# A change to a kernel

A Trainium2 kernel in raw Bass. Each change is traced through the code before it is run; then its result is given, and at the end why.

## The inputs

From the reference program:

~~~python
D_MODEL = 2048
BATCH = 1
SEQ = 256
DEPTH = 1
HEAD_DIM = 128
N_HEADS = 4
BRANCH_WIDTH = N_HEADS * HEAD_DIM
N_BRANCHES = 4
DIFF_DIM = HEAD_DIM // 2
IDX_HEADS = 16
IDX_DIM = 64
TOPK_MAX = 256
DILATED_CONFIGS = ((128, 1), (512, 4), (2048, 16))
N_BUCKETS = 32
MAX_DISTANCE = 2048
BLOCK_Q = 128
RMS_EPS = 1e-6
N_BIAS_HEADS = 3 * N_HEADS
QKV_COLS = 3 * BRANCH_WIDTH
IN_SIZES = (N_BRANCHES * BRANCH_WIDTH, N_BRANCHES * D_MODEL, QKV_COLS, IDX_HEADS * IDX_DIM,
            IDX_DIM, IDX_HEADS, QKV_COLS, N_HEADS, QKV_COLS, QKV_COLS)
IN_OFFSETS = tuple(int(o) for o in np.cumsum(IN_SIZES)[:-1])
N_IN = int(sum(IN_SIZES))
MIX_WIDTH = D_MODEL
GROUP_WIDTH = MIX_WIDTH // 4
N_HEADS_PER_MIXER = GROUP_WIDTH // HEAD_DIM
CHUNK = 128
SHORT_CONV = 3
CONFORMER_CONV = 31
POOL_WINDOWS = (2, 4, 8, 16)
POOL_GROUP = GROUP_WIDTH // len(POOL_WINDOWS)
D_FF = ((8 * D_MODEL // 3 + 255) // 256) * 256
PLE_DIM = 256
EPS = 1e-6
A_COLS = 2 * GROUP_WIDTH
def setup_inputs(seed=0):
    out = dict(first_inputs(seed))
    for name, value in second_inputs(seed + 1).items():
        if name != "x":
            out[name + "_2"] = value
    return out
def setup_inputs(seed=0):
    import zlib
    import numpy as np
    out = dict(_drawn_inputs(seed))
    spreads = {}
    factors = {'diff_lk1': 5.892,
     'diff_lq2': 6.225,
     'diff_subln_w': 3.534,
     'sgu_ln_g_2': 6.134,
     'sgu_ln_b_2': 33.152,
     'sgu_b_2': 4.474,
     'cf_conv_b_2': 5.005,
     'cf_ln_g_2': 3.726,
     'cf_ln_b_2': 8.0,
     'norm_ple_g_2': 34.9,
     'pool_scale_2': 3.158,
     'norm_ffn_g_2': 3.449}
    for name, (base, spread) in spreads.items():
        noise = np.random.default_rng([zlib.crc32(name.encode()), seed]).standard_normal(out[name].shape)
        drawn = base * np.exp(spread * noise) if base else spread * noise
        out[name] = jnp.asarray(drawn.astype(out[name].dtype))
    for name, factor in factors.items():
        out[name] = (out[name] * factor).astype(out[name].dtype)
    return out
~~~

## The kernel

This version passes the check below. Parts that the changes do not touch are left out, as marked.

~~~python
from contextlib import ExitStack
import numpy as np
import concourse.bass as bass
from concourse import mybir
F32 = mybir.dt.float32
F32R = mybir.dt.float32r
I32 = mybir.dt.int32
ACT = mybir.ActivationFunctionType
ALU = mybir.AluOpType
AX = mybir.AxisListType
NEG = -1.0e30
TAKEN = -3.0e38
# ... lines 13 to 28 left out
def flat(ap):
    return ap.rearrange("p a b -> p (a b)")
# ... lines 31 to 34 left out
        self.number, self.name, self.kind, self.W, self.cols, self.parts = number, name, kind, W, cols, parts
        self.first, self.last = first, first + len(parts) - 1
# ... lines 37 to 39 left out
        self.freed = self.crossed = 0
# ... lines 41 to 52 left out
def plan(A):
# ... lines 54 to 109 left out
    def down(js, turn):
# ... lines 111 to 139 left out
    freed, crossed = {True: 0, False: 0}, 0
    for g in groups:
        freed[g.by_act] += g.kind != "S"
        g.freed = freed[g.by_act]
# ... lines 144 to 149 left out
def fills(units):
    def first(name):
# ... lines 152 to 169 left out
        after, slot = free.pop(0)
# ... lines 171 to 194 left out
def build_hybrid(nc, A, C, out, scratch):
    with ExitStack() as ctx:
        def sem(name):
            return ctx.enter_context(nc.semaphore(name))
        def sb(name, shape, dt=F32, where=None):
            return (where or ctx).enter_context(nc.sbuf_tensor(name, shape, dt))
        hi = [sb(f"hi{i}", [128, UNIT], F32R) for i in range(H)]
        raw, lo = [], []
        for i in range(R):
# ... lines 204 to 209 stand in the diff
        for b in range(4):
            with ExitStack() as here:
                sb(f"below raw in Y{b}", [128, b * UNIT], F32, here) if b else None
                in_raw = sb(f"raw in Y{b}", [128, UNIT], F32, here)
            with ExitStack() as here:
                sb(f"below lo in Y{b}", [128, b * UNIT], F32, here) if b else None
# ... lines 216 to 221 stand in the diff
        VC = sb("VC", [128, 93])
# ... lines 223 to 225 left out
        sb("to 64 bytes", [128, 19])
# ... lines 227 to 237 left out
        with ExitStack() as p1:
# ... lines 239 to 242 left out
            YN = sb("YN", [128, 2, 512], F32, p1)
# ... lines 244 to 253 left out
        with ExitStack() as p1:
            GSFH = sb("GSFH", [128, 4, 4, 128], F32R, p1)
            GSFL = sb("GSFL", [128, 4, 4, 128], F32R, p1)
            GCG = sb("GCG", [128, 1024], F32, p1)
# ... lines 258 to 270 left out
        M, THG = [M0[:, :], M1[:, :], M2[:, :], M3[:, :]], [THG0[:, :], THG1[:, :]]
        with ExitStack() as p2:
            sb("below X", [128, 8192], F32, p2)
            X = sb("X", [128, 2, 2048], F32, p2)
            FW = sb("FW", [128, 2048], F32, p2)
        with ExitStack() as p3:
# ... lines 277 to 280 left out
            B = sb("B", [128, 4, 1024], F32, p3)
# ... lines 282 to 285 left out
            SW = sb("SW", [128, 4, 128], F32, p3)
# ... lines 287 to 290 left out
        with ExitStack() as p4:
            S1B = sb("S1B", [128, 512], F32, p4)
            SU3 = sb("SU3", [128, 512], F32, p4)
            CG = sb("CG", [128, 1024], F32, p4)
            THF = sb("THF", [128, 1024], F32, p4)
            HB = sb("HB", [128, 2, 512], F32, p4)
# ... lines 297 to 301 left out
            PP = sb("PP", [128, 2, 256], F32, p4)
# ... lines 303 to 323 left out
        psB = ctx.enter_context(nc.psum_tensor("psB", [128, 2, 1024], F32))
# ... lines 325 to 333 left out
        SUB, lam, pr, s2 = small(1), small(1), small(2), small(2)
# ... lines 335 to 345 left out
        hi_made, lo_made, unit_done = sem("hi_made"), sem("lo_made"), sem("unit_done")
# ... lines 347 to 349 left out
        bank_act, bank_dve, crossed = sem("bank_act"), sem("bank_dve"), sem("crossed")
# ... lines 351 to 367 left out
        flip_turned, flip_high, flip_low = sem("flip_turned"), sem("flip_high"), sem("flip_low")
        branch_added, fw_landed = sem("branch_added"), sem("fw_landed")
        xr_landed = [sem(f"xr_landed{i}") for i in range(4)]
        ss1_made, h_made, ss2_made, ss3_made, ss4_made, ss5_made = [sem(n) for n in (
# ... lines 372 to 378 stand in the diff
        gelu_sq, gelu_in, gelu_th = sem("gelu_sq"), sem("gelu_in"), sem("gelu_th")
# ... lines 380 to 382 left out
        mix_high, mix_low, short_taps = sem("mix_high"), sem("mix_low"), sem("short_taps")
        ffn_scales, p_landed, p_turned, ph_made, pt_made = [sem(n) for n in (
            "ffn_scales", "p_landed", "p_turned", "ph_made", "pt_made")]
        form_made, sf_sum, sf_high, sf_low = [sem(n) for n in ("form_made", "sf_sum", "sf_high", "sf_low")]
        squares_turned, squares_moved = sem("squares_turned"), sem("squares_moved")
        sum_copied, gate_made, up_made, gates_ready = [sem(n) for n in ("sum_copied", "gate_made", "up_made", "gates_ready")]
        fg_tanh, ple_scale, ple_tanh, ple_sum, fg_landed = [sem(n) for n in (
            "fg_tanh", "ple_scale", "ple_tanh", "ple_sum", "fg_landed")]
        half_done, r5_made, scaled_act, scaled_dve, out_stored = [sem(n) for n in (
# ... lines 392 to 402 left out
        def block_of(j):
            return j % 2
        def turned(n):
            return n + 1 - sum(m < n for m in MOVES)
        def squared(n):
# ... lines 408 to 417 stand in the diff
            return g.name[1] + (GATES if g.name[0] == "S" else 0)
        def copied(g, n):
            return sum_copied, 4 * order(g) + {"P1": 1, "P5": 2, "U2": 3, "U3": 4}[n]
        def opened(m, n):
            return gate_made, 2 * m + {"t1": 1, "t0": 2}[n]
# ... lines 423 to 428 left out
        def up(j, n):
            return up_made, GATES + 3 * j + {"t0": 1, "t1": 2, "hidden": 3}[n]
# ... lines 431 to 434 left out
        def done(name):
            return named[name].last + 1
        def bank(g):
            return psA[:, g.pair, :] if g.pair < 2 else psB[:, 0, :]
        def quarter(g, name):
            n = g.banks[name]
            c = slice(512 * (n % 2), 512 * (n % 2) + 512)
# ... lines 442 to 445 left out
        def halves(g):
            name, n = g.name
# ... lines 448 to 454 stand in the diff
        ATTEND = {s + i: (b, i) for b, s, n in ((0, 32, 6), (1, 43, 6), (2, 59, 11), (3, 75, 6)) for i in range(n)}
        OUT, MIXERS, OUT2 = [named[n].first for n in (("out", 0), ("cf", 0), ("out2", 0))]
        EARLY = (MIXERS + 26, MIXERS + 29, MIXERS + 30)
        ATTENDED = {38: 0, 49: 1, 72: 2, 81: 3}
# ... lines 459 to 474 stand in the diff
        TAPS = [(j, c) for j in range(31) for c in range(2)]
# ... lines 476 to 494 left out
        def cols(f):
            return X[:, :, 512 * f:512 * f + 512]
        def scale_cols(gcol, f):
            return [VC[:, gcol + 4 * f + k:gcol + 4 * f + k + 1] for k in range(4)]
        outv = out[0].rearrange("(t p) n -> p t n", p=128)
        xv = A["x"][0].rearrange("(t p) n -> p t n", p=128)
        def sync_program(e):
# ... lines 502 to 510 left out
            for n in loads[2:]:
# ... lines 512 to 515 left out
                if after:
                    e.wait_ge(unit_done, after)
# ... lines 518 to 521 left out
            for t in range(2):
                for f in (3, 2):
                    fs = slice(512 * f, 512 * f + 512)
                    e.wait_ge(scaled_dve, 2 * t + 4 - f)
# ... lines 526 to 538 stand in the diff
                             (VR[64:68, :], vec("cf_conv_b_2")), (VR[68:72, :], vec("cf_ln_g_2")),
                             (VR[72:76, :], vec("cf_ln_b_2")), (VR[76:80, :], vec("pool_scale_2")),
# ... lines 541 to 544 left out
                e.dma_start(dst, src).then_inc(vr_landed, 16)
            e.wait_ge(rb_filled, 1)
            e.dma_start(RB[0:32, :], A["rel_bias"]).then_inc(rb_landed, 16)
            for dst, src in ((OH[0:33, :, :], C["c_oh"]), (CM[:, :], C["c_cm"]), (FB, rows(A["fox_b_f"], 4)),
                             (LQ[:, 0:64], rows(A["diff_lq1"], 64)), (LQ[:, 64:128], rows(A["diff_lk1"], 64)),
                             (LQ[:, 128:192], rows(A["diff_lq2"], 64)), (LQ[:, 192:256], rows(A["diff_lk2"], 64))):
                e.dma_start(dst, src).then_inc(oh_landed, 16)
# ... lines 552 to 554 left out
            e.dma_start(scratch[8:12, :], G[0:4, 1, :]).then_inc(bias_out, 16)
# ... lines 556 to 577 stand in the diff
            def three(dst, A2, B2, first, last):
                e.matmul(dst, A2[0], B2[0], start=first, stop=False, skip_group_check=True)
                e.matmul(dst, A2[0], B2[1], start=False, stop=False, skip_group_check=True)
                return e.matmul(dst, A2[1], B2[0], start=False, stop=last, skip_group_check=True)
            def operand(name, kb):
                if name in ("branch", "out", "out2", "down"):
                    return YH[kb // 4][:, kb % 4, :], YL[kb // 4][:, kb % 4, :]
# ... lines 585 to 587 left out
            def await_operand(g, i):
# ... lines 589 to 593 left out
                elif name == "branch":
                    e.wait_ge(flip_low, n // 4 + 1)
                elif name == "out":
                    e.wait_ge(flip_low, MERGED + i + 1)
                elif name in ("cf", "v2", "u2", "zd", "scc", "sch", "bg"):
                    e.wait_ge(flip_low, FIRST + i + 1)
                elif name == "out2":
                    e.wait_ge(mix_low, i + 1)
                elif name == "down":
                    e.wait_ge(flip_low, HIDDEN + n // 4 + i + 1)
                elif name == "proj":
                    e.wait_ge(pt_made, 1)
                else:
                    e.wait_ge(flip_low, THIRD + i + 1)
# ... lines 608 to 694 left out
            def mixed(u):
# ... lines 696 to 701 left out
                t0, t1 = slice(0, 128), slice(128, 256)
# ... lines 703 to 754 left out
            def unit(u):
# ... lines 756 to 780 left out
                for j, (_, kb) in enumerate(part):
                    first = i == 0 and j == 0
# ... lines 783 to 887 left out
            def attend(b, i):
                h = value_of(b, i)
                if h is not None:
                    n, hs = HEAD0[b] + h, slice(128 * h, 128 * h + 128)
                    src, v = h % 2, V2[:, b % 2]
# ... lines 893 to 905 left out
                if turn:
                    h, src = turn
# ... lines 908 to 950 left out
            def merge(f):
                src = M[f].rearrange("p (t n) -> p t n", t=2)
# ... lines 953 to 955 left out
            def turn_h(n, f):
                e.wait_ge(flip_low, n)
                flip(lambda t, k: X[:, t, 512 * f + 128 * k:512 * f + 128 * k + 128], 1)
            def spatial():
                ps, z2 = c4(psB[:, 1, :]), B[:, 0, :].rearrange("p (t n) -> p t n", t=2)
                e.wait_ge(sgu_v_made, 1)
                e.wait_ge(sw_made, 1)
                e.wait_ge(flip_low, FIRST + 4)
# ... lines 964 to 972 left out
            def side(u):
# ... lines 974 to 995 left out
                    attended(3)
# ... lines 997 to 1014 stand in the diff
                    channel_sum(psB[:, 0, 0:256], CA, channels_summed)
# ... lines 1016 to 1022 stand in the diff
                    x.then_inc(pool_dotted, 1)
                if u == MIXERS + 28:
                    e.wait_ge(cv_squared, 1)
                    channel_sum(psB[:, 0, 512:768], CB, channels_summed)
# ... lines 1027 to 1040 stand in the diff
                    e.wait_ge(flip_low, HIDDEN + j)
                    flip(lambda t, k: HB[:, t, 128 * k:128 * k + 128], 1)
                if u in TURN3:
                    e.wait_ge(bank_dve, freed(("down", LAST_DOWN + TURN3[u])))
                    e.wait_ge(pt_made, 1)
                    turn_h(THIRD + TURN3[u], TURN3[u])
# ... lines 1047 to 1052 left out
            e.transpose(psB[:, 1, 1008:1024], VN[:, :], ID[0:16, 0:16]).then_inc(nw_turned, 1)
# ... lines 1054 to 1062 left out
        def scalar_program(e):
            steps = [0]
            def finish(x):
                steps[0] += 1
                x.then_inc(act_step, 1)
                e.wait_ge(act_step, steps[0])
            def split(u):
# ... lines 1070 to 1076 left out
                if u >= H:
                    e.wait_ge(unit_done, u - H + 1)
                e.activation(hi[u % H][:, 0:m], raw[slot][:, 0:m], ACT.Copy).then_inc(hi_made, 1)
            def first_split(u, ks):
                for k in ks:
                    s = slice(512 * k, 512 * k + 512)
                    e.wait_ge(first_landed[u][k], 16)
                    e.activation(hi[u][:, s], raw[u][:, s], ACT.Copy).then_inc(first_high if k < 3 else hi_made, 1)
            def high(n, dst, pair, scale):
                ps = c4(psB[:, pair, :])
                e.wait_ge(flip_turned, turned(n))
                if isinstance(scale, float):
                    e.activation(dst, ps, ACT.Copy, scale=scale).then_inc(flip_high, 1)
                else:
                    for k in range(4):
                        x = e.activation(dst[:, k, :], ps[:, k, :], ACT.Copy, scale=scale[k])
# ... lines 1093 to 1099 stand in the diff
                    e.wait_ge(made, f)
                finish(e.activation(JK, src[:, 0, fs], ACT.Square, accum_out=dst[:, f:f + 1]))
                e.activation(JK, src[:, 1, fs], ACT.Square, accum_out=dst[:, 4 + f:5 + f]).then_inc(made, 1)
# ... lines 1103 to 1110 left out
            def turn_x(f, ks=range(4)):
                for k in ks:
# ... lines 1113 to 1115 left out
                    e.activation(XH[:, c, :], quads[f][:, k, :], ACT.Copy, scale=NW[:, c:c + 1]).then_inc(xh_made, 1)
            def attend(b, i, u):
                h = value_of(b, i)
                if h is not None and b == 2:
                    hs = slice(128 * h, 128 * h + 128)
                    e.wait_ge(values_dotted, HEAD0[b] + h + 1)
                    if h == 0:
                        e.wait_ge(flip_low, 2)
# ... lines 1124 to 1130 left out
                if turn:
# ... lines 1132 to 1136 left out
                    e.activation(PS[:, h % 2, :], PT, ACT.Copy).then_inc(probs_copied, 1)
# ... lines 1138 to 1167 left out
            def side(u):
# ... lines 1169 to 1178 left out
                if u == 6:
                    e.wait_ge(vec_turned, 1)
                    e.activation(VC[:, :], psB[:, 1, 0:93], ACT.Copy)
                    e.activation(CW[:, :], psB[:, 1, 512:636], ACT.Copy, scale=0.5).then_inc(vec_made, 1)
                    e.wait_ge(rx_spread, 1)
                    e.activation(RX[:, :], psB[:, 0, 0:256], ACT.Copy).then_inc(rx_copied, 1)
                if u == 7:
                    e.wait_ge(bias_dotted, 1)
                    e.activation(G[0:8, 0, :], psB[0:8, 0, 0:384], ACT.Copy)
                    e.activation(G[0:4, 1, :], psB[0:4, 0, 512:896], ACT.Copy).then_inc(bias_made, 1)
                if u == 12:
# ... lines 1190 to 1193 left out
                    e.activation(WI2[:, 1, :], SPREAD[:, 1, 0:16], ACT.Copy, scale=rw[:, 1:2]).then_inc(wi_made, 1)
# ... lines 1195 to 1207 left out
                if u == 26:
                    e.wait_ge(cum_dotted, 1)
                    e.activation(cq, OB[:, 0:8], ACT.Copy).then_inc(cq_made, 1)
                if u in ATTEND:
                    attend(*ATTEND[u], u)
                if u in MOVEDA:
# ... lines 1214 to 1225 stand in the diff
                if u == MIXERS + 2:
                    e.wait_ge(sb_dotted, 1)
                    e.activation(SB[:, :], psB[:, 0, 0:256], ACT.Copy).then_inc(sb_made, 1)
                if u in (MIXERS + 6, MIXERS + 15):
                    h = (u - MIXERS - 6) // 9
                    cs = slice(2 * h, 2 * h + 2)
                    e.wait_ge(bank_dve, freed(("cf", h)))
# ... lines 1233 to 1239 stand in the diff
                if u in (MIXERS + 15, MIXERS + 16):
# ... lines 1241 to 1259 left out
                if u == MIXERS + 26:
                    e.wait_ge(channels_summed, 1)
                    e.activation(ST[:, 0, :], psB[:, 0, 0:256], ACT.Copy, scale=1.0 / 512).then_inc(cm_made, 1)
# ... lines 1263 to 1278 left out
                if u in TURN2:
                    f = TURN2[u]
# ... lines 1281 to 1287 stand in the diff
                if u in TURN3:
                    f = TURN3[u]
                    high(THIRD + f, XH[:, 4 * f:4 * f + 4, :], 1, scale_cols(48, f))
            def mixed(u):
# ... lines 1292 to 1294 left out
                first, third, gates_sum = (GS1B, GSU3, GCG) if early else (S1B, SU3, CG)
                if role == "a":
                    e.wait_ge(unit_done, u + 1)
# ... lines 1298 to 1301 left out
                    elif j:
                        e.wait_ge(*up(j - 1, "hidden"))
                    else:
                        e.wait_ge(sf_low, 2)
                    e.activation(first[:, :], quarter(g, "A"), ACT.Copy).then_inc(sum_copied, 1)
                elif role == "x":
                    e.wait_ge(unit_done, u + 1)
                    if j and early:
                        e.wait_ge(*gates(j - 1, "N2"))
                    elif j:
                        e.wait_ge(*up(j - 1, "hidden"))
                    e.activation(gates_sum[:, 512:1024], quarter(g, "C"), ACT.Copy).then_inc(sum_copied, 1)
                elif role == "f":
                    e.wait_ge(unit_done, u + 1)
                    e.activation(gates_sum[:, 0:512], quarter(g, "A"), ACT.Copy).then_inc(sum_copied, 1)
                elif role == "e":
                    e.wait_ge(unit_done, u + 1)
                    if j and early:
                        e.wait_ge(*opened(j - 1, "t1"))
                    e.activation(third[:, :], quarter(g, "A"), ACT.Copy).then_inc(sum_copied, 1)
                elif role == "p0" and early:
# ... lines 1323 to 1326 left out
                    e.wait_ge(*opened(j, "t1"))
# ... lines 1328 to 1477 left out
        def vector_program(e):
            steps = [0]
            def finish(x):
                steps[0] += 1
                x.then_inc(dve_step, 1)
                e.wait_ge(dve_step, steps[0])
# ... lines 1484 to 1514 left out
            def mixed(u):
# ... lines 1516 to 1521 left out
                def form(dst, p, q):
# ... lines 1523 to 1525 left out
                    e.tensor_tensor(of[dst], of[p], of[q], ALU.subtract).then_inc(form_made, 1)
# ... lines 1527 to 1541 left out
            def gate_up(u):
# ... lines 1543 to 1546 left out
                if role == "d":
                    e.wait_ge(*copied(g, "U3"))
                    finish(e.tensor_tensor(sums1, sums1, third[:, :], ALU.add))
                    e.wait_ge(unit_done, g.first + STEPS.index("p3") + 1)
                    e.tensor_tensor(sums1, sums1, quarter(g, "D"), ALU.add).then_inc(gate_made, 1)
                elif role == "p0":
                    e.wait_ge(unit_done, g.first + STEPS.index("d") + 1)
# ... lines 1554 to 1559 left out
            def ended(g):
                name, j = g.name
                e.wait_ge(unit_done, g.last + 1)
                e.wait_ge(*copied(g, "P1"))
                if name == "gs":
                    e.tensor_tensor(GS1B[:, :], GS1B[:, :], quarter(g, "B"), ALU.add).then_inc(up_made, 1)
# ... lines 1566 to 1577 stand in the diff
                finish(e.tensor_tensor(T[:, :, :], XH[:, 0:8, :].bitcast(F32), XL[:, 0:8, :].bitcast(F32), ALU.add))
                e.tensor_tensor(S3, A11, A21, ALU.subtract)
                finish(e.tensor_tensor(S1, A21, A22, ALU.add))
                finish(e.tensor_tensor(S2, S1, A11, ALU.subtract))
                e.tensor_tensor(S4, A12, S2, ALU.subtract).then_inc(sf_sum, 1)
            def forms_low(n):
                F, FH, FL = (GSS, GSFH, GSFL) if n == 1 else (SS, SFH, SFL)
                e.wait_ge(sf_high, n)
                e.tensor_tensor(FL[:, :, :, :], F[:, :, :, :], FH[:, :, :, :].bitcast(F32), ALU.subtract).then_inc(sf_low, 1)
            def low(n, dst, dstH, pair, scale):
                ps, dH = c4(psB[:, pair, :]), dstH.bitcast(F32)
                e.wait_ge(flip_high, n + 1)
                if isinstance(scale, float):
                    e.scalar_tensor_tensor(out=dst, in0=ps, scalar=scale, in1=dH, op0=ALU.mult,
                                           op1=ALU.subtract).then_inc(flip_low, 1)
                else:
                    for k in range(4):
# ... lines 1595 to 1606 stand in the diff
                for q in range(4):
                    x = e.scalar_tensor_tensor(out=to[:, :, q, :], in0=m[:, :, q, :], scalar=scale, in1=h[:, :, q, :],
                                               op0=ALU.mult, op1=ALU.subtract)
                x.then_inc(flip_low, 1)
# ... lines 1611 to 1625 left out
            def first_split(u, ks):
                for k in ks:
# ... lines 1628 to 1632 left out
                    e.tensor_tensor(lo[u][:, s], raw[u][:, s], hi[u][:, s].bitcast(F32),
                                    ALU.subtract).then_inc(first_low if k < 3 else lo_made, 1)
# ... lines 1635 to 1815 left out
            def side(u):
# ... lines 1817 to 1824 left out
                if u == 6:
                    e.wait_ge(vec_made, 1)
                    e.tensor_scalar(SUB, VC[:, 80:81], 0.4, None, ALU.mult).then_inc(sub_made, 1)
# ... lines 1828 to 1846 left out
                if u == 25:
                    finish(e.tensor_scalar(SC[:, :], SC[:, :], -2.0e38, NEG, ALU.is_gt, ALU.mult))
                    e.wait_ge(softlog_made, 1)
                    e.scalar_tensor_tensor(out=ls, in0=FF, scalar=0.0, in1=ex, op0=ALU.min, op1=ALU.subtract).then_inc(ls_made, 1)
# ... lines 1851 to 1859 left out
                if u in ATTENDED and ATTENDED[u] < 3:
                    b = ATTENDED[u]
                    if b == 2:
                        e.wait_ge(diff_scaled, 1)
# ... lines 1864 to 1875 stand in the diff
                    f = MERGE[u]
                    low(MERGED + f, YL[f], YH[f], 1, 0.5)
                if u == MIXERS:
# ... lines 1879 to 1890 stand in the diff
                if u in CONV:
# ... lines 1892 to 1898 left out
                if u == MIXERS + 15:
                    gelu_end(B[:, 0, :], B[:, 1, :], 1)
                    finish(e.tensor_reduce(gm, B[:, 0, :].rearrange("p (g d) -> p g d", g=8), AX.X, ALU.add))
                    e.tensor_scalar(gm, gm, -1.0 / 128, None, ALU.mult).then_inc(sgu_stats, 1)
                if u == MIXERS + 17:
# ... lines 1904 to 1906 left out
                    finish(e.tensor_scalar(gy, gy, 0.5, None, ALU.mult))
# ... lines 1908 to 1914 stand in the diff
                    gelu_poly(B[:, 3, :], B[:, 2, :], 2)
# ... lines 1916 to 1920 left out
                if u == MIXERS + 26:
                    e.wait_ge(cm_made, 1)
                    e.tensor_tensor(CA[:, :, :], CA[:, :, :], over(ST[:, 0, :], 4), ALU.subtract).then_inc(ca_centered, 1)
                if u == MIXERS + 28:
# ... lines 1925 to 1930 left out
                    e.wait_ge(sb_made, 1)
# ... lines 1932 to 1956 left out
                if u in TURN2:
                    f = TURN2[u]
                    low(SECOND + f, XL[:, 4 * f:4 * f + 4, :], XH[:, 4 * f:4 * f + 4, :], 1, scale_cols(32, f))
                if u == BEGIN[0] + 3:
                    e.wait_ge(ss3_made, 4)
                    row_sums(ss3, v2)
                    mean_eps(v2, 2048)
# ... lines 1964 to 1973 stand in the diff
                if u in TURN3:
                    f = TURN3[u]
                    low(THIRD + f, XL[:, 4 * f:4 * f + 4, :], XH[:, 4 * f:4 * f + 4, :], 1, scale_cols(48, f))
# ... lines 1977 to 1982 left out
            def post(g):
# ... lines 1984 to 1998 left out
                elif name == "branch":
                    b, f = n // 4, n % 4
                    e.wait_ge(unit_done, g.last + 1)
                    if b == 0:
                        e.wait_ge(bank_act, freed(("gate", f)))
                        if f == 0:
                            e.wait_ge(flip_low, 3)
                        else:
                            e.wait_ge(flip_turned, turned(3))
# ... lines 2008 to 2017 left out
                elif name == "out":
                    e.wait_ge(unit_done, g.last + 1)
                    e.wait_ge(xr_landed[n], 16)
                    e.tensor_tensor(cols(n), cols(n), ps.rearrange("p (t n) -> p t n", t=2), ALU.add).then_inc(bank_dve, 1)
# ... lines 2022 to 2027 stand in the diff
                    e.wait_ge(sb_made, 1)
                    e.tensor_tensor(CA[:, cs, :], c4(ps)[:, 0:2, :], over(SB[:, :], 2), ALU.mult)
                    e.tensor_tensor(CB[:, cs, :], c4(ps)[:, 2:4, :], over(SB[:, :], 2), ALU.mult).then_inc(bank_dve, 1)
                elif name == "u2":
                    e.wait_ge(unit_done, g.last + 1)
                    e.tensor_tensor(c4(B[:, 3, :]), c4(ps), over(SB[:, :], 4), ALU.mult).then_inc(bank_dve, 1)
                elif name == "zd":
                    e.memset(PA[:, :, 0:16], 0.0)
                    e.wait_ge(unit_done, g.last + 1)
                    e.tensor_tensor(PA[:, :, 16:272], c4(ps), over(SB[:, :], 4), ALU.mult).then_inc(bank_dve, 1)
                elif name == "scc":
# ... lines 2039 to 2045 stand in the diff
                elif name == "sch":
                    e.memset(SCt[:, :, 0:2], 0.0)
                    e.wait_ge(unit_done, g.last + 1)
                    e.wait_ge(bank_act, freed(("scc", 0)))
                    e.tensor_tensor(SCt[:, :, 2:258], c4(ps), c4(B[:, 0, :]), ALU.mult).then_inc(bank_dve, 1)
                elif name == "bg":
                    t = c4(B[:, 3, :])
                    e.wait_ge(unit_done, g.last + 1)
                    e.tensor_tensor(t, c4(ps), c4(B[:, 2, :]), ALU.mult).then_inc(bank_dve, 1)
                    part_low(t, 1, 1.0, 4)
                elif name == "out2":
                    e.wait_ge(unit_done, g.last + 1)
                    for t in range(2):
                        c = slice(512 * n, 512 * n + 512)
# ... lines 2060 to 2070 stand in the diff
                        th = THF[:, 512 * t:512 * t + 512]
# ... lines 2072 to 2076 left out
                        e.scalar_tensor_tensor(out=X[:, t, fs], in0=th, scalar=0.5, in1=X[:, t, fs], op0=ALU.mult,
# ... lines 2078 to 2089 left out
            for u in range(n_units):
# ... lines 2091 to 2099 left out
                if u == GATE_SUMS:
                    e.wait_ge(flip_turned, turned(3))
                    input_forms(GXT, GSS)
                if u == SUMS:
                    e.wait_ge(flip_low, SECOND + 2)
# ... lines 2105 to 2192 left out
~~~

## The check

Each version is built for the chip and then run in the instruction-level simulator with its race detector on. The run must end, and the outputs must be finite and agree with the reference within bounds. A version can fail by a data race, a semaphore race, a deadlock, NaN or inf, wrong values, a read of memory that it has not written, or a refusal by the build. The simulator fills memory that was never written with NaN and refuses most reads of bytes that still belong to an earlier tile. The race detector takes semaphore waits and drains, with what follows from them, as order. Queue order serves between TensorE's matmuls and transposes, except in the row-tile case below; on another engine it does not order a compute instruction's write after an earlier compute instruction's read, whatever the distance. It also counts as data races, when nothing orders them, two engines on one PSUM bank and 32-partition quadrant, reads included; two matmuls from different row tiles of one tiling mode into one bank and quadrant; and two Pool instructions in which different Q7 cores both read or both write the same 16 partitions, the cores being counted from each operand's start partition. A wait on an engine's compute instruction covers its earlier compute instructions. Most reads of SBUF or PSUM bytes last written under another tensor's name are refused, padding included.

## Change 1, to the kernel above

~~~diff
--- before.py
+++ after.py
@@ -204,6 +204,8 @@
             with ExitStack() as here:
                 raw.append(sb(f"raw{i}", [128, UNIT], F32, here))
             lo.append(sb(f"lo{i}", [128, UNIT], F32R))
+        with ExitStack() as here:
+            in_X = sb("squares in X", [128, 4, 2, 1024], F32, here)
         XHL = sb("XHL", [128, 16, 2, 256], F32R)
         XH, XL = XHL[:, :, 0, :], XHL[:, :, 1, :]
         blocks = []
@@ -216,6 +218,7 @@
                 blocks.append((in_raw, sb(f"lo in Y{b}", [128, UNIT], F32R, here)))
         YHL = sb("YHL", [128, 4, 2, 4, 256], F32R)
         YH, YL = [[YHL[:, b, n, :, :] for b in range(4)] for n in range(2)]
+        PT2 = blocks[3][0][:, 512:1024].rearrange("p (k t) -> p k t", k=2)
         PH, PL = YHL[:, 3, 0, 0:2, :], YHL[:, 3, 1, 0:2, :]
         ID = sb("ID", [128, 128])
         TR = sb("TR", [128, 256])
@@ -372,7 +375,7 @@
             "ss1_made", "h_made", "ss2_made", "ss3_made", "ss4_made", "ss5_made")]
         srd_made, sb_dotted, sb_made = sem("srd_made"), sem("sb_dotted"), sem("sb_made")
         mixers_landed = sem("mixers_landed")
-        sw_turned, sw_made = sem("sw_turned"), sem("sw_made")
+        sw_made = sem("sw_made")
         conv_tanh, conv_taps, channels_summed, cm_made, ca_centered, cv_squared = [sem(n) for n in (
             "conv_tanh", "conv_taps", "channels_summed", "cm_made", "ca_centered", "cv_squared")]
         ca_normed, cn_made = sem("ca_normed"), sem("cn_made")
@@ -408,10 +411,14 @@
             return 2 * MOVES.index(n) + 2
         def landed_square(n):
             return 256 * (MOVES.index(n) + 1)
+        def by_squares(x):
+            return x.rearrange("p (r k t c) -> p r k t c", r=4, k=4, t=2)
         def turning(b):
-            return blocks[b][0][:, 1024:2048].rearrange("p (r k t c) -> p r k t c", r=4, k=4, t=2)
+            return by_squares(blocks[b][0][:, 1024:2048])
+        def spare(f):
+            return in_X[:, (3, 2, 3)[f], :, :]
         def moved(x):
-            return flat(x).rearrange("p (q m c) -> p m q c", q=4, m=8)
+            return x.rearrange("p (q m c) -> p m q c", q=4, m=8)
         def ordered(x):
             return x.rearrange("p k (t q c) -> p (k t) q c", t=2, q=4)
         def order(g):
@@ -448,7 +455,7 @@
             dst, n = (QI, n + 1) if name == "qi" else ({"q": QT, "k": KT}[name], n % 2)
             return dst[:, 2 * n:2 * n + 2, :]
         MERGED, FIRST, SECOND, HIDDEN, THIRD = 4, 8, 12, 16, 27
-        MOVES = (0, 1, 2)
+        MOVES = (0, 1, 2, FIRST, FIRST + 1, FIRST + 2, SECOND, SECOND + 1, SECOND + 2) + tuple(HIDDEN + j for j in range(10)) + (THIRD, THIRD + 1)
         HEADS = {13 + 2 * n: range(4 * n, 4 * n + 4) for n in range(4)}
         TOPK = {21 + n: (2 * n, 2 * n + 1) for n in range(4)}
         FORGET = {27 + h: h for h in range(4)}
@@ -459,16 +466,19 @@
         MOVEDA = {42: 0, 53: 1, 76: 2}
         LAST_GATES = named["gs", GATES - 1].first
         MERGE = {LAST_GATES + 3: 0, LAST_GATES + 5: 1, OUT: 2, OUT + 1: 3}
-        TURN1 = {OUT + 6 + 4 * f: f for f in range(4)}
-        TURN2 = {OUT2 + 6 + 4 * f: f for f in range(4)}
+        TURN1 = {OUT + 18: 3}
+        TURN2 = {OUT2 + 18: 3}
         BEGIN = [named["S", j].first for j in range(11)]
         LAST_DOWN = 4 * LAST_TURN
-        TURN3 = {named["down", LAST_DOWN + f].last + 2: f for f in range(4)}
-        TURNH = {named["down", 4 * j - 4].first + 1: j for j in range(1, 11)}
-        TURNH[BEGIN[1] + 3] = 0
+        TURN3 = {named["down", LAST_DOWN + f].last + 2: f for f in (2, 3)}
+        MOVEDX = {OUT + 8 + 4 * f: (FIRST, f, 16) for f in range(3)}
+        MOVEDX.update({OUT2 + 8 + 4 * f: (SECOND, f, 32) for f in range(3)})
+        MOVEDX.update({named["down", LAST_DOWN + f].last + 5: (THIRD, f, 48) for f in range(2)})
+        TURNH = {named["down", LAST_DOWN].first + 1: 10}
+        MOVEDH = {BEGIN[j + 1] + 8: j for j in range(10)}
         ENDED = {g.last + 1: g for g in groups if g.kind == "S"}
         GATE_SUMS = named["gate", 2].first
-        SUMS = OUT2 + 10
+        SUMS = OUT2 + 12
         FORMS_LOW = {GATE_SUMS + 1: 1, SUMS + 1: 2}
         P_TURN = named["down", LAST_DOWN].first + 3
         PLE = named["ple", 0].first
@@ -526,13 +536,15 @@
                     e.dma_start(outv[:, t, fs], PJ[:, t, fs]).then_inc(out_stored, 16)
             e.wait_ge(out_stored, 8 * 16)
         def gpsimd_program(e):
-            def move(n, b, dst):
-                squares, to = turning(b), flat(dst[:, :, :]).rearrange("p (q n) -> p q n", q=4)
+            def move(n, squares, dst):
+                to = dst.rearrange("p (q n) -> p q n", q=4)
                 e.wait_ge(squares_turned, squared(n))
                 for q in range(4):
                     for r in range(4):
                         e.dma_start(to[32 * r:32 * r + 32, q, :],
                                     squares[32 * q:32 * q + 32, r, :, :, :]).then_inc(squares_moved, 16)
+            def move_x(first, f):
+                move(first + f, by_squares(spare(f)[:, 0, :]), spare(f)[:, 1, :])
             e.wait_ge(unit_done, 1)
             for dst, src in ((VR[0:16, :], vec("norm_w")), (VR[16:32, :], vec("norm_mix_g_2")),
                              (VR[32:48, :], vec("norm_ffn_g_2")), (VR[48:64, :], vec("norm_ple_g_2")),
@@ -556,22 +568,36 @@
             e.wait_ge(bias_out, 32)
             e.dma_start(BT[:, :, :], bass.AP(scratch.tensor, scratch.offset, [[1, 128], [384, 12], [1, 256]])).then_inc(bt_landed, 16)
             for b in range(3):
-                move(b, b, YN)
+                move(b, turning(b), flat(YN[:, :, :]))
             e.wait_ge(flip_turned, turned(MERGED + 3))
             for f in range(4):
                 e.dma_start(cols(f), xv[:, :, 512 * f:512 * f + 512]).then_inc(xr_landed[f], 16)
                 if f == 0:
                     e.dma_start(FW[:, :], rows(A["final_norm_w"], 2048)).then_inc(fw_landed, 16)
+            for f in range(3):
+                move_x(FIRST, f)
             e.wait_ge(unit_done, done(("out", 3)))
             e.wait_ge(srd_made, 1)
             e.dma_start(LG[:, 0, :], rows(A["sgu_ln_g_2"], 512)).then_inc(mixers_landed, 16)
             e.dma_start(LG[:, 1, :], rows(A["sgu_ln_b_2"], 512)).then_inc(mixers_landed, 16)
             e.dma_start(BS[:, :], rows(A["sgu_b_2"], 512)).then_inc(mixers_landed, 16)
             e.dma_start(PW[:, :, :], A["pool_w_2"][0].rearrange("g c d -> c g d")).then_inc(mixers_landed, 16)
-            e.dma_start(B[:, 1, 0:512].rearrange("p (h s) -> p h s", h=4),
-                        A["sgu_w_2"][0].rearrange("h t s -> t h s")).then_inc(mixers_landed, 16)
+            for r in range(4):
+                e.dma_start(B[32 * r:32 * r + 32, 1, 0:512].rearrange("p (m c) -> p m c", m=16),
+                            A["sgu_w_2"][0][:, :, 32 * r:32 * r + 32].rearrange("h (q i) s -> i (h q) s", i=32)
+                            ).then_inc(mixers_landed, 16)
+            for f in range(3):
+                move_x(SECOND, f)
             e.wait_ge(unit_done, done(("out2", 3)))
-            e.dma_start(PP[:, :, :], A["p_2"][0, 0].rearrange("(t p) c -> p t c", p=128)).then_inc(p_landed, 16)
+            for r in range(4):
+                for k in range(2):
+                    c = 128 * k + 32 * r
+                    e.dma_start(PP[32 * r:32 * r + 32, k, :].rearrange("p (m c) -> p m c", m=8),
+                                A["p_2"][0, 0][:, c:c + 32].rearrange("(m i) c -> i m c", i=32)).then_inc(p_landed, 16)
+            for j in range(10):
+                move(HIDDEN + j, turning(block_of(j)), flat(HB[:, :, :]))
+            for f in range(2):
+                move_x(THIRD, f)
             e.wait_ge(unit_done, done(("down", LAST_DOWN + 3)))
             e.dma_start(FG[:, :], rows(A["final_norm_g_2"], 2048)).then_inc(fg_landed, 16)
         def tensor_program(e):
@@ -997,18 +1023,12 @@
                 if u in MERGE:
                     merge(MERGE[u])
                 if u in TURN1:
-                    e.wait_ge(h_made, TURN1[u] + 1)
+                    e.wait_ge(h_made, 4)
                     turn_h(FIRST + TURN1[u], TURN1[u])
                 if u == MIXERS + 2:
                     e.wait_ge(srd_made, 1)
                     e.wait_ge(ss2_made, 4)
                     e.matmul(psB[:, 0, 0:256], ONE, ST[:, 0, :], start=True, stop=True).then_inc(sb_dotted, 1)
-                if u == MIXERS + 5:
-                    e.wait_ge(mixers_landed, 5 * 16)
-                    e.wait_ge(sb_made, 1)
-                    for h in range(4):
-                        x = e.transpose(psB[:, 0, 128 * h:128 * h + 128], B[:, 1, 128 * h:128 * h + 128], ID[:, :])
-                    x.then_inc(sw_turned, 1)
                 if u == MIXERS + 26:
                     e.wait_ge(conv_taps, 124)
                     e.wait_ge(sw_made, 1)
@@ -1016,7 +1036,7 @@
                 if u == MIXERS + 28:
                     ps, w4 = c4(psB[:, 1, :]), c4(B[:, 3, :])
                     e.wait_ge(pool_ready, 1)
-                    e.wait_ge(mixers_landed, 5 * 16)
+                    e.wait_ge(mixers_landed, 8 * 16)
                     e.wait_ge(sgu_made, 1)
                     for g in range(4):
                         x = e.matmul(ps[:, g, :], PW[:, g, :], w4[:, g, :], start=True, stop=True)
@@ -1027,14 +1047,6 @@
                 if u in TURN2:
                     e.wait_ge(bank_dve, freed(("out2", TURN2[u])))
                     turn_h(SECOND + TURN2[u], TURN2[u])
-                if u == P_TURN:
-                    ps = psB[:, 1, 0:512].rearrange("p (k t) -> p k t", k=2)
-                    e.wait_ge(p_landed, 16)
-                    e.wait_ge(flip_low, HIDDEN + 11)
-                    for k in range(2):
-                        for t in range(2):
-                            x = e.transpose(ps[:, k, 128 * t:128 * t + 128], PP[:, t, 128 * k:128 * k + 128], ID[:, :])
-                    x.then_inc(p_turned, 1)
                 if u in TURNH:
                     j = TURNH[u]
                     e.wait_ge(*up(j, "hidden"))
@@ -1093,7 +1105,14 @@
                     x.then_inc(flip_high, 1)
             def high_moved(n, dst, src, scale):
                 e.wait_ge(squares_moved, landed_square(n))
-                e.activation(ordered(dst), moved(src[:, :, :]), ACT.Copy, scale=scale).then_inc(flip_high, 1)
+                if isinstance(scale, list):
+                    for k in range(4):
+                        x = e.activation(dst[:, k, :].rearrange("p (t q c) -> p t q c", t=2, q=4),
+                                         src.rearrange("p (q k t c) -> p k t q c", q=4, k=4, t=2)[:, k, :, :, :],
+                                         ACT.Copy, scale=scale[k])
+                    x.then_inc(flip_high, 1)
+                    return
+                e.activation(ordered(dst), moved(src), ACT.Copy, scale=scale).then_inc(flip_high, 1)
             def squares(f, src, dst, made):
                 fs = slice(512 * f, 512 * f + 512)
                 if f:
@@ -1214,12 +1233,15 @@
                     b = MOVEDA[u]
                     if b == 2:
                         e.wait_ge(sub_made, 1)
-                    high_moved(b, YH[b], YN, SUB if b == 2 else 0.5)
+                    high_moved(b, YH[b], flat(YN[:, :, :]), SUB if b == 2 else 0.5)
                 if u in ATTENDED and ATTENDED[u] == 3:
                     high(3, YH[3], 0, 0.5)
                 if u in MERGE:
                     f = MERGE[u]
                     high(MERGED + f, YH[f], 1, 0.5)
+                if u in MOVEDX:
+                    first, f, g = MOVEDX[u]
+                    high_moved(first + f, XH[:, 4 * f:4 * f + 4, :], spare(f)[:, 1, :], scale_cols(g, f))
                 if u in TURN1:
                     f = TURN1[u]
                     high(FIRST + f, XH[:, 4 * f:4 * f + 4, :], 1, scale_cols(16, f))
@@ -1233,7 +1255,7 @@
                     e.activation(CB[:, cs, :], CB[:, cs, :], ACT.Tanh, scale=0.5).then_inc(conv_tanh, 1)
                 if u == MIXERS + 12:
                     e.wait_ge(bank_act, freed(("v2", 0)))
-                    e.wait_ge(sw_turned, 1)
+                    e.wait_ge(sw_made, 1)
                     gelu_inner(B[:, 0, :], B[:, 1, :])
                 if u == MIXERS + 14:
                     gelu_outer(B[:, 1, :], 1)
@@ -1281,7 +1303,10 @@
                     high(SECOND + f, XH[:, 4 * f:4 * f + 4, :], 1, scale_cols(32, f))
                 if u == P_TURN:
                     e.wait_ge(p_turned, 1)
-                    e.activation(PH, psB[:, 1, 0:512].rearrange("p (k t) -> p k t", k=2), ACT.Copy).then_inc(ph_made, 1)
+                    e.activation(PH, PT2, ACT.Copy).then_inc(ph_made, 1)
+                if u in MOVEDH:
+                    j = MOVEDH[u]
+                    high_moved(HIDDEN + j, YH[block_of(j)], flat(HB[:, :, :]), 1.0)
                 if u in TURNH:
                     j = TURNH[u]
                     high(HIDDEN + j, YH[block_of(j)], 1, 1.0)
@@ -1566,12 +1591,16 @@
                     return
                 e.tensor_tensor(S1B[:, :], S1B[:, :], quarter(g, "B"), ALU.add).then_inc(up_made, 1)
                 e.wait_ge(*gate(j, "gated"))
-                e.wait_ge(flip_turned, turned(HIDDEN + j - 1))
                 e.scalar_tensor_tensor(out=HB[:, 1, :], in0=quarter(g, "A"), scalar=r2h[:, 1:2], in1=CG2, op0=ALU.mult,
                                        op1=ALU.mult).then_inc(up_made, 1)
                 e.wait_ge(*up(j, "t0"))
                 e.scalar_tensor_tensor(out=HB[:, 0, :], in0=S1B[:, :], scalar=r2h[:, 0:1], in1=CG1, op0=ALU.mult,
                                        op1=ALU.mult).then_inc(up_made, 1)
+                if j < 10:
+                    e.wait_ge(*up(j, "t1"))
+                    turn_squares(HB, turning(block_of(j)), 1)
+                    e.wait_ge(*up(j, "hidden"))
+                    turn_squares(HB, turning(block_of(j)), 0)
             def input_forms(T, F):
                 A11, A12, A21, A22 = [T[:, k:k + 4, t:t + 128] for t in (0, 128) for k in (0, 4)]
                 S1, S2, S3, S4 = [F[:, n, :, :] for n in range(4)]
@@ -1595,12 +1624,24 @@
                         x = e.scalar_tensor_tensor(out=dst[:, k, :], in0=ps[:, k, :], scalar=scale[k], in1=dH[:, k, :],
                                                    op0=ALU.mult, op1=ALU.subtract)
                     x.then_inc(flip_low, 1)
-            def turn_squares(src, b, t):
-                e.transpose(turning(b)[:, :, :, t, :].rearrange("p r k c -> p k r c"),
+            def turn_squares(src, to, t):
+                e.transpose(to[:, :, :, t, :].rearrange("p r k c -> p k r c"),
                             src[:, t, :].rearrange("p (k r c) -> p k r c", k=4, r=4)).then_inc(squares_turned, 1)
+            def turn_x_squares(f):
+                for t in range(2):
+                    turn_squares(cols(f), by_squares(spare(f)[:, 0, :]), t)
             def low_moved(n, dst, dstH, src, scale):
-                to, m, h = ordered(dst), moved(src[:, :, :]), ordered(dstH).bitcast(F32)
                 e.wait_ge(flip_high, n + 1)
+                if isinstance(scale, list):
+                    to, h = [x.rearrange("p k (t q c) -> p k t q c", t=2, q=4) for x in (dst, dstH.bitcast(F32))]
+                    m = src.rearrange("p (q k t c) -> p k t q c", q=4, k=4, t=2)
+                    for k in range(4):
+                        for t in range(2):
+                            x = e.scalar_tensor_tensor(out=to[:, k, t, :, :], in0=m[:, k, t, :, :], scalar=scale[k],
+                                                       in1=h[:, k, t, :, :], op0=ALU.mult, op1=ALU.subtract)
+                    x.then_inc(flip_low, 1)
+                    return
+                to, m, h = ordered(dst), moved(src), ordered(dstH).bitcast(F32)
                 if scale is None:
                     e.tensor_tensor(to, m, h, ALU.subtract).then_inc(flip_low, 1)
                     return
@@ -1864,12 +1905,12 @@
                     else:
                         e.wait_ge(heads_read, heads_before(b, 4))
                     for t in range(2):
-                        turn_squares(YN, b, t)
+                        turn_squares(YN, turning(b), t)
                 if u in MOVEDA:
                     b = MOVEDA[u]
                     if b == 2:
                         e.wait_ge(sub_made, 1)
-                    low_moved(b, YL[b], YH[b], YN, SUB if b == 2 else 0.5)
+                    low_moved(b, YL[b], YH[b], flat(YN[:, :, :]), SUB if b == 2 else 0.5)
                 if u in ATTENDED and ATTENDED[u] == 3:
                     low(3, YL[3], YH[3], 0, 0.5)
                 if u in MERGE:
@@ -1879,12 +1920,17 @@
                     mix_scales()
                 if u == MIXERS + 2:
                     e.memset(HP[:, :, 0:30], 0.0)
+                if u in MOVEDX:
+                    first, f, g = MOVEDX[u]
+                    kb = slice(4 * f, 4 * f + 4)
+                    low_moved(first + f, XL[:, kb, :], XH[:, kb, :], spare(f)[:, 1, :], scale_cols(g, f))
                 if u in TURN1:
                     f = TURN1[u]
                     low(FIRST + f, XL[:, 4 * f:4 * f + 4, :], XH[:, 4 * f:4 * f + 4, :], 1, scale_cols(16, f))
                 if u == MIXERS + 5:
-                    e.wait_ge(sw_turned, 1)
-                    e.tensor_tensor(SW[:, :, :], psB[:, 0, 0:512].rearrange("p (h s) -> p h s", h=4),
+                    e.wait_ge(mixers_landed, 8 * 16)
+                    finish(e.transpose(B[:, 1, 512:1024], B[:, 1, 0:512]))
+                    e.tensor_tensor(SW[:, :, :], B[:, 1, 512:1024].rearrange("p (h s) -> p h s", h=4),
                                     over(TR[:, 0:128], 4), ALU.mult).then_inc(sw_made, 1)
                 if u == MIXERS + 6:
                     conv_start(0)
@@ -1908,7 +1954,7 @@
                     e.tensor_tensor(gm, gm, gy, ALU.mult).then_inc(sgu_stats, 1)
                 if u == MIXERS + 20:
                     e.wait_ge(sgu_applied, 2)
-                    e.wait_ge(mixers_landed, 5 * 16)
+                    e.wait_ge(mixers_landed, 8 * 16)
                     finish(e.tensor_tensor(z2, z2, over(LG[:, 0, :], 2), ALU.mult))
                     e.tensor_tensor(z2, z2, over(LG[:, 1, :], 2), ALU.add).then_inc(sgu_v_made, 1)
                 if u == MIXERS + 22:
@@ -1964,10 +2010,16 @@
                     rsqrt(v2, rr_, w2_)
                     finish(e.tensor_scalar(hr2, rr_, 0.5, None, ALU.mult))
                     e.tensor_tensor(r2h, hr2, rr_, ALU.mult).then_inc(ffn_scales, 1)
+                if u == P_TURN - 1:
+                    e.wait_ge(p_landed, 8 * 16)
+                    e.wait_ge(unit_done, done(("S", 10)))
+                    e.transpose(flat(PT2), flat(PP[:, :, :])).then_inc(p_turned, 1)
                 if u == P_TURN:
                     e.wait_ge(ph_made, 1)
-                    e.tensor_tensor(PL, psB[:, 1, 0:512].rearrange("p (k t) -> p k t", k=2), PH.bitcast(F32),
-                                    ALU.subtract).then_inc(pt_made, 1)
+                    e.tensor_tensor(PL, PT2, PH.bitcast(F32), ALU.subtract).then_inc(pt_made, 1)
+                if u in MOVEDH:
+                    j = MOVEDH[u]
+                    low_moved(HIDDEN + j, YL[block_of(j)], YH[block_of(j)], flat(HB[:, :, :]), None)
                 if u in TURNH:
                     j = TURNH[u]
                     low(HIDDEN + j, YL[block_of(j)], YH[block_of(j)], 1, 1.0)
@@ -2022,6 +2074,9 @@
                     e.wait_ge(ss1_made, n + 1)
                     e.wait_ge(fw_landed, 16)
                     e.tensor_tensor(cols(n), cols(n), over(FW[:, 512 * n:512 * n + 512], 2), ALU.mult).then_inc(h_made, 1)
+                    if n < 3:
+                        e.wait_ge(h_made, n + 1)
+                        turn_x_squares(n)
                 elif name == "cf":
                     cs = slice(2 * n, 2 * n + 2)
                     e.wait_ge(unit_done, g.last + 1)
@@ -2039,7 +2094,7 @@
                     gelu_end(B[:, 3, :], B[:, 2, :], 2)
                     ps, t4 = [x.rearrange("p (h t s) -> p h t s", h=4, t=2) for x in (psB[:, 1, :], B[:, 2, :])]
                     e.wait_ge(spatial_dotted, 1)
-                    e.wait_ge(mixers_landed, 5 * 16)
+                    e.wait_ge(mixers_landed, 8 * 16)
                     e.tensor_tensor(t4[:, :, 0, :], ps[:, :, 0, :], c4(BS[:, :]), ALU.add)
                     finish(e.tensor_tensor(t4[:, :, 1, :], ps[:, :, 1, :], c4(BS[:, :]), ALU.add))
                     e.tensor_tensor(B[:, 3, :], B[:, 3, :], B[:, 2, :], ALU.mult).then_inc(sgu_made, 1)
@@ -2060,11 +2115,17 @@
                         x = e.scalar_tensor_tensor(out=X[:, t, c], in0=X[:, t, c], scalar=r1[:, t:t + 1],
                                                    in1=ps[:, 512 * t:512 * t + 512], op0=ALU.mult, op1=ALU.add)
                     x.then_inc(bank_dve, 1)
+                    if n < 3:
+                        e.wait_ge(bank_dve, g.freed)
+                        turn_x_squares(n)
                 elif name == "down":
                     f = n % 4
                     e.wait_ge(unit_done, g.last + 1)
                     e.wait_ge(bank_dve, g.freed - 1)
                     e.tensor_tensor(cols(f), cols(f), ps.rearrange("p (t n) -> p t n", t=2), ALU.add).then_inc(bank_dve, 1)
+                    if n in (LAST_DOWN, LAST_DOWN + 1):
+                        e.wait_ge(bank_dve, g.freed)
+                        turn_x_squares(f)
                 elif name == "ple" and n < 3:
                     fs = slice(512 * n, 512 * n + 512)
                     for t in range(2):
~~~

### Trace

**Step 1. Hunks in order.**
- `in_X` [128,4,2,1024] F32 is 32 KiB, opened and closed before `XHL` [128,16,2,256], so it lies on the same bytes.
- `PT2` is a view of columns 512:1024 of the raw tensor in Y3.
- `sw_turned` is dropped. `by_squares` and `spare(f)` = quads 3, 2, 3 are added, and `moved` takes a flat operand.
- `MOVES` grows from 3 to 21 entries.
- `TURN1`, `TURN2`, `TURN3` and `TURNH` shrink. `MOVEDX` and `MOVEDH` are new, and `SUMS` moves by 2.
- GpSimd: `move` is generalised, and `sgu_w_2` and `p_2` load as 4 and 8 DMAs.
- TensorE: the `SW` and `P` transposes go, and `h_made` becomes 4.
- ScalarE and VectorE: `high_moved`/`low_moved` get list scales, and 32x32 transposes are added in the posts and in `ended`.
- Counts: `mixers_landed` 8*16, `p_landed` 8*16.

**Step 2. Layout of the moved X path.** `turn_squares` puts token 128t+32q+i, channel 128k+32r+c at partition 32q+c, columns (r,k,t,i). `move` copies squares [32q.., r] to [32r.., q], giving partition 32r+c, columns (q,k,t,i). The list branch reads `"p (q k t c) -> p k t q c"` and writes `"p k (t q c)"`. The channel is 128k plus the partition and the token is 128t+32q+i, so the values are right. Each operand has at most three free dims.

**Step 3. `sgu_w_2`.** B[32r+i, 32m+c] with m=(h q) holds w[h, 32q+i, 32r+c]. The 32x32 transpose gives partition 32r+c = s and column 128h+32q+i = (h, t), as the PE transpose did. (h q) merges because 4*32*128 = 128*128. There are 4+4 = 8 DMAs, matching 128. ScalarE overwrites `B[:, 1, :]` only after `sw_made`. The removed PE block also waited `sb_made`. At MIXERS+26 `conv_taps` 124 follows VectorE's cf post, which waits `sb_made`, so bank order survives.

**Step 4. `p_2`.** PP[32r+i, k, 32m+c] = p[32m+i, 128k+32r+c]. The transpose gives PT2[32r+c, k, 32m+i], which is right. 4*2 = 8 DMAs meet 128. PT2 is elements 512..1023 of Y3, PH 0..511 and PL 1024..1535, so they are disjoint. Whether a ring slot still uses Y3 after S 10 is decided in left-out lines.

**Step 5. Hidden path.** In `ended(j)`, `HB` is written, turned into `turning(j % 2)`, moved back into `HB`, then read by both engines at BEGIN[j+1]+8. The removed `flip_turned` wait guarded `HB` against PE reads. Is it replaced? VectorE's `low_moved` waits `flip_high`, so ScalarE has read. The later `gated` wait stands before the next HB write, though its increment is unprinted. Turn j+1 follows `low_moved` j, so the moves do not overlap here. Hidden 10 keeps the PE path, which waits `flip_low` 26, the count after hidden 9.

**Step 6. Quad 3 in the X path.** `high(FIRST + 3)` writes quad 3, where spare(2) lies. It waits for a PE turn that waited `flip_low` 11, incremented by `low_moved` f=2. That closes.

**Step 7. Quad 2.** At OUT+16 ScalarE writes XH of kb 8..11 for f=2. VectorE's `low_moved` f=1 at OUT+12 reads `in_X[:, 2, 1, :]`, which is kb 10 and 11. `high_moved` waits only `squares_moved`. An `h_made` 4 wait by ScalarE's `squares` beforehand would cover it, but the calls are left out. The place stays open.

**Step 8. When does turn f+1 run against moved f?** Out f covers units OUT+4f to OUT+4f+3. Turn f is in VectorE's post of out f, and moved f is at OUT+8+4f, one unit past the last unit of out f+1. On ScalarE, `side(MIXERS + 12)` waits its own `bank_act` for v2, whose last unit is MIXERS+11. A post there therefore precedes the side of last+1. VectorE's loop order is not printed, but with the same order post(out 1) with turn 9 comes before `low_moved` 8 at OUT+8. The alternating `spare` (3, 2, 3) fits that overlap, since one quad would do for f = 0 to 2 if each were consumed before the next turn.

**Step 9. Counts on `squares_moved`.** `MOVES.index(8)` = 3, so `squared(8)` = 8 and `landed_square(8)` = 4*256 = 1024. `squared(9)` = 10 and `landed_square(9)` = 1280. GpSimd runs `for f in range(3): move_x(FIRST, f)`. It waits `squares_turned` 8 and issues 16 DMAs that add 256. It then waits only `squares_turned` 10 and issues 16 more on the same semaphore. Does anything make it see move 8 landed first? `move` has no wait on `squares_moved`. VectorE's post(out 1) waits `unit_done`, `xr_landed[1]`, `ss1_made`, `fw_landed` and `h_made`, none tied to that landing in the printed lines.

**Step 10. Consequence.** ScalarE's wait for 1024 can be met by move 9's early increments while a DMA of move 8 is outstanding. The Trainium skill's DMA page says that two DMAs in flight on one semaphore can fill each other's count, and that completion is not ordered by queue. Previously turn b+1 (units 49, 72) followed `low_moved` b (42, 53), so each partial count was closed first. Moves 9 and 10, the SECOND moves, and THIRD 0 and 1 have the same shape.

**Step 11. Other places.** The posts wait `h_made` or `bank_dve` before reading X, so same-engine reads after writes are closed. `SUMS` at OUT2+12 waits `flip_low` 14, made by `low_moved` f=1 at that same unit. The old pair sat together at OUT2+10, so the order in the unit is unchanged.

**Step 12. Weighing.** Arithmetic and new operands hold. The strongest fault is the partial wait on `squares_moved` with two moves in flight, first met at OUT+8. The quad 2 overlap comes later and depends on unseen waits. If VectorE's `side(OUT + 8)` ran before its post of out 1, the count would be ordered and the version could pass. The forecast is a semaphore race on `squares_moved`.

Verdict before the run: it fails with a semaphore race (chance of passing: 36 in 100).

### Result

The version failed with a semaphore race.

~~~text
SemaphoreRace: Pool (I-17482) increments semaphore 238:squares_moved from 1024 to 1040 and is not ordered after Activation (I-1923)'s wait for it >= 1024, which can be met by Pool (I-17465) (incremented it to 784), Pool (I-17466) (incremented it to 800), Pool (I-17467) (incremented it to 816), Pool (I-17468) (incremented it to 832), Pool (I-17469) (incremented it to 848), Pool (I-17470) (incremented it to 864), Pool (I-17471) (incremented it to 880), Pool (I-17472) (incremented it to 896), Pool (I-17473) (incremented it to 912), Pool (I-17474) (incremented it to 928), Pool (I-17475) (incremented it to 944), Pool (I-17476) (incremented it to 960), Pool (I-17477) (incremented it to 976), Pool (I-17478) (incremented it to 992), Pool (I-17479) (incremented it to 1008), Pool (I-17480) (incremented it to 1024) and also by Pool (I-17466) (incremented it to 800), Pool (I-17467) (incremented it t
~~~

## Trying a fix

Steps 9 and 10 found it: Activation's wait for `squares_moved` 1024 counts move 8, while move 9's first DMA raises 1024 to 1040 unordered. The cure tried here makes every `move` land before the next is issued. Step 7's open quad 2 overwrite gets a `flip_low` wait. The message is cut.

~~~diff
--- before.py
+++ after.py
@@ -544,4 +544,5 @@
                         e.dma_start(to[32 * r:32 * r + 32, q, :],
                                     squares[32 * q:32 * q + 32, r, :, :, :]).then_inc(squares_moved, 16)
+                e.wait_ge(squares_moved, landed_square(n))
             def move_x(first, f):
                 move(first + f, by_squares(spare(f)[:, 0, :]), spare(f)[:, 1, :])
@@ -1242,4 +1243,6 @@
                 if u in MOVEDX:
                     first, f, g = MOVEDX[u]
+                    if f == 2:
+                        e.wait_ge(flip_low, first + 2)
                     high_moved(first + f, XH[:, 4 * f:4 * f + 4, :], spare(f)[:, 1, :], scale_cols(g, f))
                 if u in TURN1:
~~~

Pool now waits for 1024 before move 9 starts, so its increments follow the counted ones; the same holds for the SECOND, HIDDEN and THIRD moves. At f = 2, `flip_low` 10 or 14 comes from the f = 1 `low_moved`, four units earlier, so it needs nothing later and covers both engines' reads of quad 2. No memory is added. The risk is a fault hidden so far, most likely in reuse of `HB` or the Y blocks by left-out lines. Chance of passing: 70 in 100.

The patched version deadlocked.

~~~text
DeadlockException: Deadlock detected!
simulate(): machine quiescent with 30 timeline(s) still parked — deadlock:
  core 0 I-16789: parked on DeviceAcquire { device: Engine { engine: PE, component: WAIT_STAGE }, role: OTHER, parts: DeviceParts { mask: 65535, mode: 0 } }
  core 0 I-16789: parked on SemWait { wait: SyncWait { sync_type: semaphore, id: 189, ant_name: Some("flip_low"), wait_mode: sem_ge_imm, wait_value: Some(29), wait_reg: None }, receive_overhead_ns: 29 }
  core 0 I-16790: parked on DeviceAcquire { device: Engine { engine: PE, component: WAIT_STAGE }, role: OTHER, parts: DeviceParts { mask: 65535, mode: 0 } }
  core 0 I-16791: parked on DeviceAcquire { device: Engine { engine: PE, component: WAIT_STAGE }, role: OTHER, parts: DeviceParts { mask: 65535, mode: 0 } }
[cut]
~~~

### A second try, on top of the first

The first fault is gone; another one, which it hid, now shows. PE waits for `flip_low` 29, which is `THIRD + 2` in `turn_h` for f = 2. That count needs `low_moved` of `THIRD + 1`, placed at `last + 5` of down 1. The PE turn stands at `last + 2` of down 2. The old `TURNH` key for 10 and the wait `HIDDEN + n // 4 + i + 1` make the last downs likely two units long, so the turn comes at `last + 4` of down 1. ScalarE's `high` for it then waits for PE before reaching `high_moved` 28: a cycle. The change's `MOVEDX` line with `last + 5` sets it off. The list is cut. The moves must come before that turn; `last + 2`, the old turns' place, does it, and leaves the operand order alone.

~~~diff
--- before.py
+++ after.py
@@ -474,5 +474,5 @@
         MOVEDX = {OUT + 8 + 4 * f: (FIRST, f, 16) for f in range(3)}
         MOVEDX.update({OUT2 + 8 + 4 * f: (SECOND, f, 32) for f in range(3)})
-        MOVEDX.update({named["down", LAST_DOWN + f].last + 5: (THIRD, f, 48) for f in range(2)})
+        MOVEDX.update({named["down", LAST_DOWN + f].last + 2: (THIRD, f, 48) for f in range(2)})
         TURNH = {named["down", LAST_DOWN].first + 1: 10}
         MOVEDH = {BEGIN[j + 1] + 8: j for j in range(10)}
~~~

`low_moved` 28 now stands before the PE turn of f = 2 whether a down is one unit long or two. The old turns at `last + 2` already needed the down's post, so the squares are turned by then, and Pool needs only those. `TURNH` 10 still comes first, so the `flip_low` counts keep their order. The risk is that left-out waits near `P_TURN`, or a race in the last groups, stayed hidden behind the deadlock. Chance of passing: 77 in 100.

The patched version passed the check.

The run confirms both cures for the checker; it was not run on a chip. The end-of-`move` wait gives up overlap between successive moves. With it, Pool needs more than the turned squares: it also waits for earlier moves to land. The two-unit downs remain an inference from printed lines. The `flip_low` wait for quad 2 rests on step 7's unseen calls and was not tested alone, so it may be more order than needed.

## Why change 1 failed

Two rules decide the case. The Trainium skill's DMA page says that DMAs in flight on one semaphore can fill each other's counts, and that stale data was seen on trn2, so a chip could read unlanded squares (not run). A late increment is safe once ordered after the wait or after the increments that it counted. In the old kernel, turn b+1 followed `low_moved` b, which gave that order.

The second fault was a cycle of waits: in-order engines deadlock when a turn waits for a count that is made at a later unit, behind work that needs the turn. Before the change, all four `THIRD` turns stood at `last + 2`, so each `low` came before the next turn.

The trace in hindsight. The forecast was right, and by the true cause. Steps 9 and 10 decided it.

The trace did not find the deadlock. Step 6 checked the turn of `FIRST + 3` against its last move but not the `THIRD` keys, where `last + 5` of down 1 falls behind `last + 2` of down 2. The race stopped the first run before that place.

Step 8 rested on VectorE's unprinted order of post before side, and the result bears it out for this pair. Step 7 left the quad 2 overlap open; the patched version guards it with a wait, so its pass does not tell whether unseen waits already did. Step 4's doubt about Y3 is cleared by that pass only for the checker. Step 5 left the increment of `gated` unseen.

To carry over. When a DMA stream with one cumulative semaphore is moved so that its producer runs a step ahead, check that each issue of the next batch is ordered after the wait for the previous one, or after that batch's landing. If it is not, add that wait or give batches that can be in flight together separate semaphores. When steps are rescheduled by unit, also compare each wait's unit with the unit that makes its count, at every stage that uses the new keys.
